# Transformer block with modulated norms, two gated feed-forwards, convolution and differential attention

A Trainium2 kernel in Tile, and a series of changes to it. Each change is traced through the code, then its result is given.

The kernel streams weight tiles by DMA into `rawp` and splits each into a rounded high part and a remainder, on the Scalar and the Vector engine. `mm3` multiplies these with split activations into PSUM banks of `accp` and `tpp`. In the second `ffn` (base 96) `stage_a` and the `AHEAD_2` loop first leave partial sums of chunks 0 to 13 in `parts`; the `REST_2` groups then finish all 22 chunks, some as pairs through `pair_first`, which forms Strassen-like combinations for the last block of rows. A finished chunk passes `finish`, a crossbar transpose and `joined`, which writes its `aT` tile for the down projection. `after_tiles` and `tick` place deferred work after a number of weight tiles, while semaphores and slot waits are generated from the tile accesses.

## The inputs

The reference program's inputs, by name, type and shape:

~~~text
x: float32 [1, 256, 2048]
c: float32 [1, 2048]
positions: int32 [1, 256]
w_ada: float32 [1, 2048, 18432]
b_ada: float32 [1, 18432]
ffn1_norm: float32 [1, 2048]
ffn1_w_gu: float32 [1, 2048, 11264]
ffn1_w_down: float32 [1, 5632, 2048]
mix_norm: float32 [1, 2048]
w_in: float32 [1, 2048, 5120]
q_norm: float32 [1, 64]
k_norm: float32 [1, 64]
lambda_q1: float32 [1, 64]
lambda_k1: float32 [1, 64]
lambda_q2: float32 [1, 64]
lambda_k2: float32 [1, 64]
subln: float32 [1, 128]
conv_w: float32 [1, 31, 1024]
conv_b: float32 [1, 1024]
conv_ln_g: float32 [1, 1024]
conv_ln_b: float32 [1, 1024]
w_out: float32 [1, 2048, 2048]
ffn2_norm: float32 [1, 2048]
ffn2_w_gu: float32 [1, 2048, 11264]
ffn2_w_down: float32 [1, 5632, 2048]
~~~

## The kernel

This version passes the check below. Parts that the changes do not touch are left out, as marked.

~~~python
from collections import deque
from contextlib import ExitStack, nullcontext
import numpy as np
import concourse.bass as bass
import concourse.tile as tile
from concourse import mybir
from concourse._compat import with_exitstack
F32 = mybir.dt.float32
F32R = mybir.dt.float32r
BF16 = mybir.dt.bfloat16
I32 = mybir.dt.int32
U16 = mybir.dt.uint16
AF = mybir.ActivationFunctionType
ALU = mybir.AluOpType
AX = mybir.AxisListType
P = 128
D = 2048
S = 256
NT = 2
KT = 16
F = 5632
NCH = 22
NFT = 44
H = 8
DH = 64
CK = 31
UNITS = 3
PRE = 3
DVE_COLS = 2
SOONER = 150
AHEAD = 3
EXT = (1,) * 8 + (2,) * 4 + (3,) * 3
LOADS = [(0,), (1,), (2, 3), (4, 5), (6, 7)] + [(c,) for c in range(8, NCH)]
BY_TILE = 5
X_BEHIND = 2
AGAIN = [4, 5, 6]
EARLY = [[3, 8, 9], [4, 5, 6], [7, 10, 11], [12, 13, 14]]
EARLY_3 = [13, 14]
DUE = ((8, 4), (16, 6), (22, 8), (57, 16), (108, 24), (151, 32))
TAPS = (6, 5, 6, 6, 6, 6, 8, 6, 6, 6)
TAPS_OUT = 12
WIDE = tuple(range(CK - 9, CK - 1))
SEVEN = (3, 5, 8, 10, 13, 15, 17)
KEPT = 7
CROSSBAR = {0: False, 96: True}
AHEAD_2 = (1,) * 6 + (2,) * 4 + (3,) * 4
REST_2 = (6, 10, 14, 7, 0, 11, 16, 8, 2, 12, 18, 9, 4, 20, 13)
PAIRS_2 = (0, 2, 4, 14, 16, 18, 20)
ROOM_2 = (2, 2, 2, 1, 0, 0, 0)
RMS_EPS = 1e-6
LN_EPS = 1e-5
LAM_INIT = 0.8 - 0.6 * float(np.exp(-0.3 * 0))
NEG = -1e30
_COLS = {}
def _cols():
    pos = 0
    for name, n in (("c", KT), ("bada", 144), ("ident", P), ("n1", 16), ("nm", 16), ("n2", 16), ("convw", 8 * CK),
                    ("convb", 8), ("lng", 8), ("lnb", 8), ("subln", 1), ("qn", DH), ("kn", DH), ("lam", 4 * DH),
                    ("inv", 32), ("mask", P)):
        _COLS[name] = (pos, n)
        pos += n
    return pos
NCOLS = _cols()
@with_exitstack
def block_kernel(ctx: ExitStack, tc: tile.TileContext, x_in, pos_in, w_ada, small, w_gu1, w_dn1,
                 w_in, w_out, w_gu2, w_dn2, out):
    nc = tc.nc
    const = ctx.enter_context(tc.tile_pool(name="const", bufs=1))
    cbp = ctx.enter_context(tc.tile_pool(name="cbp", bufs=1))
    blkp = ctx.enter_context(tc.tile_pool(name="blkp", bufs=32))
    rawp = ctx.enter_context(tc.tile_pool(name="rawp", bufs=4))
    whp = ctx.enter_context(tc.tile_pool(name="whp", bufs=4))
    wlp = ctx.enter_context(tc.tile_pool(name="wlp", bufs=4))
    tmpp = ctx.enter_context(tc.tile_pool(name="tmpp", bufs=6))
    smp = ctx.enter_context(tc.tile_pool(name="smp", bufs=8))
    dramp = ctx.enter_context(tc.tile_pool(name="dramp", bufs=1, space=bass.MemoryType.DRAM))
    accp = ctx.enter_context(tc.tile_pool(name="accp", bufs=6, space=bass.MemoryType.PSUM))
    tpp = ctx.enter_context(tc.tile_pool(name="tpp", bufs=2, space=bass.MemoryType.PSUM))
    uid = [0]
    def nm(s):
        uid[0] += 1
        return f"{s}_{uid[0]}"
    def blk(shape, dtype=F32):
        return blkp.tile(shape, dtype, tag="blk", name=nm("blk"))
    def tmp(shape, dtype=F32):
        return tmpp.tile(shape, dtype, tag="tmp", name=nm("tmp"))
    def sm(shape, tag="sm"):
        return smp.tile(shape, F32, tag=tag, name=nm(tag))
    def acc_tile(shape=(P, 512)):
        return accp.tile(list(shape), F32, tag="acc", name=nm("acc"))
    def tp_tile(shape=(P, 512)):
        return tpp.tile(list(shape), F32, tag="tp", name=nm("tp"))
    cst = const.tile([P, NCOLS], F32, name="cst")
    pos_i = const.tile([P, NT], I32, name="pos_i")
    xb = [[blk([P, 1024]) for _ in range(2)] for _ in range(NT)]
    def xs(n, t):
        return xb[t][n // 2][:, n % 2 * 512:n % 2 * 512 + 512]
    first_cols = _COLS["nm"][0]
    nc.sync.dma_start(out=cst[:, :first_cols], in_=small[:, :first_cols])
    def load_x(t):
        for h in range(2):
            ld = nc.sync.dma_start(out=xb[t][h], in_=x_in[t * P:(t + 1) * P, h * 1024:(h + 1) * 1024])
        return ld
    load_x(0)
    def col(name):
        p0, n = _COLS[name]
        return cst[:, p0:p0 + n]
    ident = col("ident")
    c_col = const.tile([P, KT], F32, name="c_col")
    identb = const.tile([P, P], BF16, name="identb")
    maskb = const.tile([P, P], BF16, name="maskb")
    half = const.tile([P, 8], F32, name="half")
    nc.gpsimd.memset(half, -0.5)
    nc.scalar.activation(out=c_col, in_=col("c"), func=AF.Silu)
    c_bc = cbp.tile([P, D], F32, tag="c_bc", name="c_bc")
# ... lines 116 to 121 left out
    def rstd_of(ss, n, count, eps):
        nc.vector.tensor_scalar(out=ss, in0=ss, scalar1=1.0 / count, scalar2=eps, op0=ALU.mult, op1=ALU.add)
        nc.gpsimd.tensor_tensor(out=ss, in0=ss, in1=half[:, :n], op=ALU.pow)
    bg = deque()
    def fill(n):
        while n > 0 and bg:
            units, fn = bg.popleft()
            fn()
            n -= units
    def drain():
        fill(1000)
    later = []
    def after_tiles(n, fn):
        later.append([n, fn])
    def tick():
        for e in later:
            e[0] -= 1
        while later and later[0][0] <= 0:
            later.pop(0)[1]()
    def flush():
        while later:
            later.pop(0)[1]()
    ada_cols = {}
    def ada(j):
        g = j // 8
        if g not in ada_cols:
            ada_cols[g] = const.tile([P, 8], F32, name=f"ada{g}")
        raw = rawp.tile([P, D], F32, tag="raw", name=nm("raw"))
# ... lines 150 to 158 left out
    def ada_until(j):
        while ada_next[0] < j:
            ada(ada_next[0])
            ada_next[0] += 1
# ... lines 163 to 178 left out
    scales = const.tile([P, 3 * KT], F32, name="scales")
    def modulation(base, k, norm):
        if (base, k) not in mods and base > 0:
# ... lines 182 to 184 left out
            G = scales[:, base // 3 + k0:base // 3 + k0 + 4]
# ... lines 186 to 189 left out
        elif (base, k) not in mods:
# ... lines 191 to 193 left out
            G = scales[:, base // 3 + k:base // 3 + k + 1]
# ... lines 195 to 198 left out
    def first_modulation():
        ada_cols[0] = const.tile([P, 8], F32, name="ada0")
# ... lines 201 to 216 left out
    def gate(base, scale):
# ... lines 218 to 223 left out
        def rest():
            tp = tp_tile()
            nc.tensor.transpose(tp[:KT, :P], g, ident)
            row = tmp([KT, P])
            nc.scalar.copy(out=row, in_=tp[:KT, :P])
            line = dramp.tile([KT, P], F32, name=nm("gate_line"))
            nc.sync.dma_start(out=line, in_=row)
            for pr in range(2):
                b = blk([P, 2, 512])
                src = line[8 * pr:8 * pr + 8, :].rearrange("k p -> (k p)").partition_broadcast(P)
                nc.sync.dma_start(out=b.rearrange("p a b -> p (a b)"), in_=src)
                res.extend((b[:, 0, :], b[:, 1, :]))
        after_tiles(1, rest)
        return res
    w_dma = [None]
    def w_tile(src, held=False, ks=(0, 4), small_raw=False):
        k0, n = ks[0], ks[1] - ks[0]
        src = src.rearrange("p (k n) -> p k n", k=4)
        if not small_raw:
            raw = rawp.tile([P, 4, 512], F32, tag="raw", name=nm("raw"))
            w_dma[0] = nc.sync.dma_start(out=raw[:, :n, :], in_=src[:, k0:k0 + n, :])
        views = {}
        for h in range(0, n, 2):
            m = min(2, n - h)
            if small_raw:
                part = blk([P, 2, 512])
                w_dma[0] = nc.sync.dma_start(out=part[:, :m, :], in_=src[:, k0 + h:k0 + h + m, :])
                rw = part[:, :m, :]
            else:
                rw = raw[:, h:h + m, :]
            hi = blk([P, 2, 512], F32R) if held else whp.tile([P, 2, 512], F32R, tag="whi", name=nm("whi"))
            nc.scalar.copy(out=hi[:, :m, :], in_=rw)
            lo = blk([P, 2, 512], F32R) if held else wlp.tile([P, 2, 512], F32R, tag="wlo", name=nm("wlo"))
            nc.vector.tensor_sub(out=lo[:, :m, :], in0=rw, in1=hi[:, :m, :].bitcast(F32))
            for j in range(m):
                views[k0 + h + j] = (hi[:, j, :], lo[:, j, :])
        return lambda j: views[j]
    def w_first(cs, held):
        n = len(cs)
        raw = blk([P, 2, 512])
        w_dma[0] = nc.sync.dma_start(out=raw[:, :n, :], in_=w_gu1[cs[0]:cs[0] + n, 0].rearrange("c p n -> p c n")[:, :, :512])
        hi = blk([P, 2, 512], F32R) if held else whp.tile([P, 2, 512], F32R, tag="whi", name=nm("whi"))
        lo = blk([P, 2, 512], F32R) if held else wlp.tile([P, 2, 512], F32R, tag="wlo", name=nm("wlo"))
        def split():
            nc.scalar.copy(out=hi[:, :n, :], in_=raw[:, :n, :])
            nc.vector.tensor_sub(out=lo[:, :n, :], in0=raw[:, :n, :], in1=hi[:, :n, :].bitcast(F32))
        return [lambda j, i=i: (hi[:, i, :], lo[:, i, :]) for i in range(n)], split
    def mm3(acc, a, w, start, stop, lo_last=False, more=False):
        ah, al = a
# ... lines 273 to 280 left out
    def behind(t):
        return tc.issue_after(last_mm[0].ins) if t else nullcontext()
    def mm_tile(accs, w, act, k0, start, stop, ts=(0, 1), ks=(0, 4), more=False):
        for j in range(*ks):
            for t in ts:
                last_mm[0] = mm3(accs[t], act(k0 + j, t), w(j), start and j == ks[0], stop and j == ks[1] - 1,
                                 more=more)
        tick()
    def split_from_psum(tp, hi, lo):
        nc.scalar.copy(out=hi, in_=tp)
        nc.vector.tensor_sub(out=lo, in0=tp, in1=hi.bitcast(F32))
    def square_sum(n, t, dst, vec=False):
        q = tmp([P, 512])
# ... lines 294 to 298 left out
    class Norm:
        def __init__(self, base, norm, ss_, dve_cols=2):
            self.base, self.norm, self.ss, self.dve_cols = base, norm, ss_, dve_cols
            self.r = [None] * NT
            self.hh, self.hl = [None] * 4, [None] * 4
            self.done = set()
            self.open = {}
        def rstd(self, t):
            r = sm([P, 1], "rstd")
            nc.vector.tensor_reduce(out=r, in_=self.ss[:, t, :], axis=AX.X, op=ALU.add)
            rstd_of(r, 1, D, RMS_EPS)
            self.r[t] = r
        def begin(self, kb, t, vec):
# ... lines 312 to 321 left out
        def transposed(self, xn):
            tp = tp_tile((P, 4, P))
            for j in range(4):
                nc.tensor.transpose(tp[:, j, :], xn[:, j * P:(j + 1) * P], ident)
            return tp, tmp([P, 4, P])
        def tile(self, src, hf, dst):
            k, ts = dst
            G, SH = modulation(self.base, k, self.norm)
            hi = self.hh[k // 4][:, k % 4, ts]
            nc.scalar.activation(out=hi, in_=src, func=AF.Identity, scale=G, bias=SH)
            nc.vector.tensor_scalar(out=hf, in0=src, scalar1=G, scalar2=SH, op0=ALU.mult, op1=ALU.add)
            self.last = nc.vector.tensor_sub(out=self.hl[k // 4][:, k % 4, ts], in0=hf, in1=hi.bitcast(F32))
        def begin_first(self):
            self.hh[0], self.hl[0] = blk([P, 4, S], F32R), blk([P, 4, S], F32R)
            tps = [tp_tile((P, 2, S)) for _ in range(2)]
            self.raws = [tps[j // 2][:, j % 2, :] for j in range(4)]
        def begin_sums(self, t):
            self.done.add((0, t))
            for n in range(4):
                square_sum(n, t, self.ss, n % 2 == 1)
            self.rstd(t)
        def begin_norm(self, t):
            self.xn = tmp([P, 512])
            nc.scalar.activation(out=self.xn, in_=xs(0, t), func=AF.Identity, scale=self.r[t])
        def begin_transposes(self, t):
            for j in range(4):
                nc.tensor.transpose(self.raws[j][:, t * P:(t + 1) * P], self.xn[:, j * P:(j + 1) * P], ident)
        def piece(self, kb, t, fine=False):
            if (kb, t) in self.done:
                return
            self.done.add((kb, t))
            xn = self.begin(kb, t, fine)
            if fine:
                tp, hf = self.transposed(xn)
                for j in range(4):
                    self.tile(tp[:, j, :], hf[:, j, :], (4 * kb + j, slice(t * P, (t + 1) * P)))
                return
            self.open[kb, t] = xn
            after_tiles(1, lambda: self.complete(kb, t))
        def complete(self, kb, t):
            if (kb, t) not in self.open:
                return
            tp, hf = self.transposed(self.open.pop((kb, t)))
            hi = self.hh[kb][:, :, t * P:(t + 1) * P]
            lo = self.hl[kb][:, :, t * P:(t + 1) * P]
            for j in range(4):
                G, SH = modulation(self.base, 4 * kb + j, self.norm)
                if j < self.dve_cols:
                    nc.vector.tensor_scalar(out=hf[:, j, :], in0=tp[:, j, :], scalar1=G, scalar2=SH, op0=ALU.mult,
                                            op1=ALU.add)
                else:
                    nc.scalar.activation(out=hf[:, j, :], in_=tp[:, j, :], func=AF.Identity, scale=G, bias=SH)
            nc.scalar.copy(out=hi, in_=hf)
            nc.vector.tensor_sub(out=lo, in0=hf, in1=hi.bitcast(F32))
        def act(self, k, t):
            self.complete(k // 4, t)
            sl_ = (slice(None), k % 4, slice(t * P, (t + 1) * P))
            return self.hh[k // 4][sl_], self.hl[k // 4][sl_]
    HOLD = 3
    HOLD_DN = 3
    def down_strassen(w_dn, aT, a_act, gate_of, evac_last, share, pend, finish):
        order = ((0, 0), (0, 1), (1, 0), (1, 1))
        kept = {}
        in_c_bc = cbp.tile([P, 2, 2, 4, P], F32R, tag="c_bc", name="in_c_bc")
        def sums_of(c):
# ... lines 387 to 399 left out
            if keep:
                if i < 2:
                    sp = in_c_bc[:, i]
                else:
                    sp = blk([P, 2, 4, P], F32R)
                hi, lo = sp[:, 0], sp[:, 1]
            else:
                hi, lo = tmp([P, 4, P], F32R), tmp([P, 4, P], F32R)
            nc.scalar.copy(out=hi, in_=q)
            nc.vector.tensor_sub(out=lo, in0=q, in1=hi.bitcast(F32))
            res = [(hi[:, i], lo[:, i]) for i in range(4)]
            if keep:
                kept[c] = res
            return res
        def split(src, n):
            hi = whp.tile([P, 2, 512], F32R, tag="whi", name=nm("whi"))
            lo = wlp.tile([P, 2, 512], F32R, tag="wlo", name=nm("wlo"))
            nc.scalar.copy(out=hi[:, :n, :], in_=src)
            nc.vector.tensor_sub(out=lo[:, :n, :], in0=src, in1=hi[:, :n, :].bitcast(F32))
            return [(hi[:, i, :], lo[:, i, :]) for i in range(n)]
        gbc = None
        todo = []
        plain = [acc_tile() for _ in range(4)]
        for np_ in range(2):
            seven = [None] * 4
            held = []
            def place(i, np_=np_):
                t, n = order[i][0], 2 * np_ + order[i][1]
                return t, n, xs(n, t)
# ... lines 429 to 433 left out
            def store(i, place=place):
                t, n, xt = place(i)
                nc.sync.dma_start(out=out[t * P:(t + 1) * P, n * 512:(n + 1) * 512], in_=xt)
            for c in range(NCH):
# ... lines 438 to 441 left out
                if c in SEVEN:
                    raw = rawp.tile([P, 4, 512], F32, tag="raw", name=nm("raw"))
                    nc.sync.dma_start(out=raw, in_=w_dn[np_, c].rearrange("p (k n) -> p k n", k=4))
                    s1, s2, s3, s4 = sums_of(c)
                    (b11,) = split(raw[:, 0:1, :], 1)
                    b21, b22 = split(raw[:, 2:4, :], 2)
                    nc.vector.tensor_sub(out=raw[:, 0:2, :], in0=raw[:, 1:4:2, :], in1=raw[:, 0:2, :])
                    t1, t3 = split(raw[:, 0:2, :], 2)
                    nc.vector.tensor_sub(out=raw[:, 3, :], in0=raw[:, 3, :], in1=raw[:, 0, :])
                    nc.vector.tensor_sub(out=raw[:, 2, :], in0=raw[:, 2, :], in1=raw[:, 3, :])
                    t4, t2 = split(raw[:, 2:4, :], 2)
                    go, end = c == SEVEN[0], c == SEVEN[-1]
                    if go:
# ... lines 455 to 472 left out
                        def step_1(u=u, p5=p5):
                            nc.vector.tensor_add(out=u[1], in0=p5, in1=u[4])
                        def step_2(u=u, p7=p7):
                            nc.vector.tensor_add(out=u[2], in0=p7, in1=u[4])
                        def step_3(u=u, p5=p5):
                            nc.vector.tensor_add(out=u[3], in0=p5, in1=u[2])
                        def add(i, u=u):
                            t, n, xt = place(i)
                            nc.vector.tensor_mul(out=u[i], in0=u[i], in1=gbc[n])
                            nc.vector.tensor_add(out=xt, in0=xt, in1=u[i])
# ... lines 483 to 504 left out
            if np_ == 0:
# ... lines 506 to 516 left out
                continue
            assert not todo
            for i, (t, n) in enumerate(order):
                with tc.issue_after(last_mm[0].ins) if i else nullcontext():
                    for c, w in held:
                        for k in range(2):
                            last_mm[0] = mm3(plain[i], a_act(2 * c + k, t), w(2 * k + n), False,
                                             c == NCH - 1 and k == 1)
                if i < 3:
                    final(i, plain[i])
# ... lines 527 to 529 left out
    def pair_sums(hh, hl):
        res = []
        for j in range(2):
# ... lines 533 to 540 left out
            nc.vector.tensor_sub(out=q[:, 3], in0=a12, in1=q[:, 1])
            hi, lo = keep[:, 0], keep[:, 1]
            nc.scalar.copy(out=hi, in_=q)
            nc.vector.tensor_sub(out=lo, in0=q, in1=hi.bitcast(F32))
            res.append([(hi[:, i], lo[:, i]) for i in range(4)])
        return res
    def pair_first(w_gu, c, pc, act, sums, banks, room):
        raws = []
        for n in range(2):
            raw = rawp.tile([P, 4, 512], F32, tag="raw", name=nm("raw"))
            w_dma[0] = nc.sync.dma_start(out=raw, in_=w_gu[c + n, pc].rearrange("p (k n) -> p k n", k=4))
            raws += [raw[:, 0:2, :], raw[:, 2:4, :]]
        b11, b21, b12, b22 = raws
        c11, c21, c12, c22 = banks
        def split(src, own=False):
            hi = blk([P, 2, 512], F32R) if own else whp.tile([P, 2, 512], F32R, tag="whi", name=nm("whi"))
            lo = blk([P, 2, 512], F32R) if own else wlp.tile([P, 2, 512], F32R, tag="wlo", name=nm("wlo"))
            nc.scalar.copy(out=hi, in_=src)
            nc.vector.tensor_sub(out=lo, in0=src, in1=hi.bitcast(F32))
            return hi, lo
        def times(acc, a, w, start=False):
            for j in range(2):
                mm3(acc, a(j), (w[0][:, j, :], w[1][:, j, :]), start and j == 0, j == 1, more=not start)
        def kept(acc):
            u = tmp([P, 512])
            nc.scalar.copy(out=u, in_=acc)
            return u
        k0 = 4 * pc
        t2 = blk([P, 2, 512])
        nc.vector.tensor_sub(out=b12, in0=b12, in1=b11)
        nc.vector.tensor_sub(out=t2, in0=b22, in1=b12)
        times(c22, lambda j: act(k0 + j, 0), split(b11, room > 0), True)
        u11 = kept(c22)
        nc.vector.tensor_sub(out=b11, in0=t2, in1=b11)
        times(c12, lambda j: sums[j][0], split(b12, room > 1), True)
        u22 = kept(c12)
        times(c22, lambda j: sums[j][1], split(t2))
        u12 = kept(c22)
        nc.vector.tensor_sub(out=t2, in0=b21, in1=t2)
        times(c21, lambda j: act(k0 + 2 + j, 1), split(t2), True)
        times(c11, lambda j: act(k0 + 2 + j, 0), split(b21), True)
        times(c22, lambda j: sums[j][2], split(b11))
        u21 = kept(c22)
        times(c12, lambda j: sums[j][3], split(b22))
        tick()
        tick()
        return [u11, u21, u12, u22]
    xd = dramp.tile([P, NT, 2, 1024], F32, name="x_kept")
    def spill(i):
        if i < 2 * NT:
            nc.sync.dma_start(out=xd[:, i // 2, i % 2], in_=xb[i // 2][i % 2])
    def fetch(h):
        for t in range(NT):
            xb[t][h] = blk([P, 1024])
            nc.sync.dma_start(out=xb[t][h], in_=xd[:, t, h])
    def ffn(st, w_gu, w_dn, gate_base, ada_a, ada_b, nxt, again, early, early_3):
        base = st.base
        act = st.act
        rows = [0]
        def ada_a_share(n):
            rows[0] += n
            if base == 0:
                ada_due(rows[0])
            else:
                ada_share(ada_a[0] * n / 4, ada_a[1])
        parts = [None] * NCH
        last_part = [None]
        def stage_a(c, w, accs, ts, n=4):
            mm_tile(accs, w, act, 0, True, True, ts, (0, n))
            if parts[c] is None:
                parts[c] = blk([P, NT, 512])
            for t in ts:
                last_part[0] = nc.scalar.copy(out=parts[c][:, t, :], in_=accs[t])
        def pieces(after=None):
            for kb in range(1, 4 if after and not any(e < 4 for e in ext) else 3):
                if ada_next[0] >= base + 8 * kb + 8:
                    with tc.issue_after(after.ins) if after else nullcontext():
                        for t in range(NT):
                            st.piece(kb, t)
        ext = [4] * NCH
        start_of = [0] * NCH
        if not st.done:
# ... lines 623 to 634 left out
            def begin_ready():
                while begun[0] < 4 and base + 2 * begun[0] + 2 <= ada_next[0]:
                    st.tile(st.raws[begun[0]], tmp([P, S]), (begun[0], slice(0, S)))
                    begun[0] += 1
# ... lines 639 to 654 left out
            def first(t):
                st.tile(st.raws[0][:, t * P:(t + 1) * P], tmp([P, P]), (0, slice(t * P, (t + 1) * P)))
# ... lines 657 to 663 left out
            with tc.manual_schedule(engines={mybir.EngineType.Activation, mybir.EngineType.DVE, mybir.EngineType.PE}):
# ... lines 665 to 677 left out
                first(1)
                with tc.issue_after(last_load.ins):
                    ada_due(rows[0])
                modulation(base, 1, st.norm)
                products(4, 0)
                for i in range(BY_TILE):
# ... lines 684 to 686 left out
                    if i == 3:
                        begin_ready()
            for i in range(BY_TILE, len(LOADS) + AHEAD):
                if i < len(LOADS):
                    if i > BY_TILE:
                        with tc.issue_after(st.last.ins):
                            load(i)
                    with tc.issue_after(w_dma[0].ins), tc.issue_after(st.last.ins):
                        ada_a_share(ext[LOADS[i][0]] * len(LOADS[i]))
                        begin_ready()
                if i >= BY_TILE + AHEAD:
                    cs = LOADS[i - AHEAD]
                    assert begun[0] >= ext[cs[0]]
                    for c in cs:
                        stage_a(c, ws[c], [acc_tile() for _ in range(NT)], (0, 1), ext[c])
                    pieces()
        else:
            first = [(c, w_tile(w_gu[c, 0], c > 0), [acc_tile() for _ in range(NT)]) for c in range(3)]
            for t in range(NT):
                for c, w, accs in first:
                    stage_a(c, w, accs, (t,))
            with tc.issue_after(st.last.ins):
                ada_a_share(12)
            for c, n in enumerate(AHEAD_2):
                start_of[c] = n
                if c < 3:
                    continue
                accs = [acc_tile() for _ in range(NT)]
                for pc in range(n):
                    ada_until(base + 8 * pc + 8)
                    pieces(last_part[0] if ada_next[0] >= base + 32 else None)
                    w = w_tile(w_gu[c, pc])
                    mm_tile(accs, w, act, 4 * pc, pc == 0, pc == n - 1)
                    ada_a_share(4)
                    pieces(last_part[0] if ada_next[0] >= base + 32 else None)
                parts[c] = blk([P, NT, 512])
                for t in range(NT):
                    last_part[0] = nc.scalar.copy(out=parts[c][:, t, :], in_=accs[t])
                spill(c - 6 if c >= 6 else 9)
        def segments(c, first, last):
            left = [(0, (ext[c], 4))] if first == 0 and ext[c] < 4 else []
            return left + [(pc, (0, 4)) for pc in range(max(first, 1) if base == 0 else first, last)]
        def add_part(c, accs):
            for t in range(NT):
                nc.vector.tensor_add(out=parts[c][:, t, :], in0=accs[t], in1=parts[c][:, t, :])
        for g in again:
            n = 4 - ext[g]
            w = w_tile(w_gu[g, 0], False, (ext[g], 4))
            accs = [acc_tile() for _ in range(NT)]
            mm_tile(accs, w, act, 0, True, True, (0, 1), (ext[g], 4))
            ext[g] = 4
            add_part(g, accs)
            ada_a_share(n)
            pieces(last_part[0])
        for i_g, g in enumerate(early):
            if nxt is norm_m and i_g == 0:
                with tc.issue_after(w_dma[0].ins):
                    nc.sync.dma_start(out=cst[:, first_cols:], in_=small[:, first_cols:])
                    nc.sync.dma_start(out=pos_i, in_=pos_in)
            accs, begun_ = {}, {}
            for c in g:
                accs[c] = [acc_tile() for _ in range(NT)]
                begun_[c] = ext[c] < 4
                if ext[c] < 4:
                    w = w_tile(w_gu[c, 0], False, (ext[c], 4))
                    mm_tile(accs[c], w, act, 0, True, False, (0, 1), (ext[c], 4))
                    ada_a_share(4 - ext[c])
                    ext[c] = 4
                    pieces(last_part[0])
            for c in g:
                upto = 3 if c in early_3 else 2
                for pc in range(1, upto):
                    ada_until(base + 8 * pc + 8)
                    pieces(last_part[0])
                    w = w_tile(w_gu[c, pc])
                    mm_tile(accs[c], w, act, 4 * pc, pc == 1 and not begun_[c], pc == upto - 1)
                    ada_a_share(4)
                add_part(c, accs[c])
                start_of[c] = upto
        aT = [None] * NCH
        def finish(c, accs, us=None):
            p = parts[c] or blk([P, NT, 512])
            m = tmp([P, NT, 256]) if CROSSBAR[base] else p[:, :, 256:]
            for t in range(NT):
                gu = p[:, t, :] if us or parts[c] else accs[t]
                if us or parts[c]:
                    nc.vector.tensor_add(out=gu, in0=accs[t], in1=us[t] if us else gu)
                nc.scalar.activation(out=p[:, t, :256], in_=gu[:, :256], func=AF.Silu)
                nc.vector.tensor_mul(out=m[:, t, :], in0=p[:, t, :256], in1=gu[:, 256:])
            if CROSSBAR[base]:
                planes, turned = p[:, 0, :].bitcast(U16), p[:, 1, :].bitcast(U16)
                nc.scalar.copy(out=planes.rearrange("p (b f) -> p b f", b=2),
                               in_=m.rearrange("p t f -> p (t f)").bitcast(U16).rearrange("p (f b) -> p b f", b=2))
            def rest():
                if CROSSBAR[base]:
                    nc.sync.dma_start_transpose(out=turned.rearrange("p (j s) -> p j s", s=P), in_=planes)
                    after_tiles(2, joined)
                    return
                tp = tp_tile((P, 2, S))
                for t in range(NT):
                    for i in range(2):
                        nc.tensor.transpose(tp[:, i, t * P:(t + 1) * P], m[:, t, i * P:(i + 1) * P], ident)
                halves(tp)
            def joined():
                src = p[:, 0, :].rearrange("p (i t s) -> p i t s", i=2, t=NT)
                nc.scalar.copy(out=src.bitcast(U16).rearrange("p i t (s b) -> p b t i s", b=2),
                               in_=turned.rearrange("p (b t i s) -> p b t i s", b=2, t=NT, i=2))
                halves(src.rearrange("p i t s -> p i (t s)"))
            def halves(src):
                a = blk([P, 2, 2, S], F32R)
                split_from_psum(src, a[:, 0], a[:, 1])
                aT[c] = a
            after_tiles(1, rest)
        groups = [[0, 1, 2]] + [[c] for c in range(3, NCH)] if base == 0 else [[c] for c in REST_2]
        pend = []
        pairs = 0
        for i_g, g in enumerate(groups):
            if base > 0 and i_g == 1:
                ada_until(base + 32)
                pieces(last_part[0])
                for t in range(NT):
                    st.complete(3, t)
                sums = pair_sums(st.hh[3], st.hl[3])
            if base > 0 and g[0] in PAIRS_2:
                c = g[0]
                banks = [acc_tile(), acc_tile()]
                banks += [tp_tile(), tp_tile()] if pairs % 2 else [acc_tile(), acc_tile()]
                pairs += 1
                us = pair_first(w_gu, c, 3, act, sums, banks, ROOM_2[pairs - 1])
                for pc in range(start_of[c], 3):
                    for n in range(2):
                        w = w_tile(w_gu[c + n, pc])
                        mm_tile(banks[2 * n:2 * n + 2], w, act, 4 * pc, False, pc == 2, more=True)
                        ada_share(ada_b[0], ada_b[1])
                        while pend:
                            finish(*pend.pop(0))
                        if parts[c] and pc == start_of[c]:
                            for t in range(NT):
                                u = parts[c + n][:, t, :]
                                nc.vector.tensor_add(out=u, in0=us[2 * n + t], in1=u)
                                us[2 * n + t] = u
                for n in range(2):
                    pend.append((c + n, banks[2 * n:2 * n + 2], us[2 * n:2 * n + 2]))
                continue
            accs = {c: [acc_tile() for _ in range(NT)] for c in g}
            for i, (pc, ks) in enumerate(segments(g[0], start_of[g[0]], 4)):
                ada_until(base + 8 * pc + 8)
                pieces(last_part[0])
                for c in g:
                    w = w_tile(w_gu[c, pc], False, ks)
                    mm_tile(accs[c], w, act, 4 * pc, i == 0, pc == 3, (0, 1), ks)
                    ext[c] = 4
                    if len(g) > 1:
                        ada_a_share(ks[1] - ks[0])
                        pieces(last_part[0])
                    else:
                        ada_share(ada_b[0], ada_b[1])
                    if i == 0:
                        while pend:
                            finish(*pend.pop(0))
            for c in g:
                pend.append((c, accs[c]))
        def a_act(k, t):
            a = aT[k // 2]
            return a[:, 0, k % 2, t * P:(t + 1) * P], a[:, 1, k % 2, t * P:(t + 1) * P]
# ... lines 852 to 904 left out
    nlam = const.tile([P, 1], F32, name="nlam")
    sl = const.tile([P, 1], F32, name="sl")
    lsum = const.tile([P, 2], F32, name="lsum")
    def attention_constants():
        nc.vector.tensor_copy(out=identb, in_=ident)
        nc.vector.tensor_copy(out=maskb, in_=col("mask"))
        pos_f = const.tile([P, NT], F32, name="pos_f")
        nc.vector.tensor_copy(out=pos_f, in_=pos_i)
        ang = const.tile([P, NT, 32], F32, name="ang")
# ... lines 914 to 939 left out
        for name, sc in (("qn", 0.125), ("kn", 1.0)):
            g = col(name)
            gc = const.tile([P, NT, DH], F32, name=f"gc_{name}")
            gs = const.tile([P, NT, DH], F32, name=f"gs_{name}")
# ... lines 944 to 995 left out
        def rest():
            tp = tp_tile((P, 2, S))
            for t in range(NT):
                for i in range(2):
                    nc.tensor.transpose(tp[:, i, t * P:(t + 1) * P], us[t][:, i * P:(i + 1) * P], ident)
            uT[cc] = blk([P, 2, S])
            nc.scalar.copy(out=uT[cc], in_=tp)
            if cc % 2:
                for i in range(2):
                    bg.append((0, lambda i=i: conv_tap(cc, i, CK - 1)))
                for j in WIDE:
                    bg.append((3, lambda j=j: conv_wide(cc // 2, j)))
            for j in reversed(range(CK)):
                for i in range(2):
                    if j not in WIDE and not (cc % 2 and j == CK - 1):
                        bg.append((1, lambda i=i, j=j: conv_tap(cc, i, j)))
        after_tiles(1, rest)
    qT, kz, vv, rq_of = {}, {}, {}, {}
    def qk_chunk(name, g, accs):
# ... lines 1015 to 1023 left out
        def transposed(t, A):
            tp = tp_tile((P, 4, P))
            Af = A.rearrange("p h d -> p (h d)")
            for i in range(4):
                nc.tensor.transpose(tp[:, i, :], Af[:, i * P:(i + 1) * P], ident)
            ts = slice(t * P, (t + 1) * P)
            if name == "q":
                nc.scalar.copy(out=dst[:, :, ts], in_=tp)
            else:
                nc.scalar.copy(out=dst[0][:DH, :, ts], in_=tp[:DH])
                nc.scalar.copy(out=dst[1][DH:, :, ts], in_=tp[DH:])
        for t in range(NT):
# ... lines 1036 to 1043 left out
            A = tmp([P, 8, DH])
            nc.vector.tensor_mul(out=A, in0=a3, in1=gc[:, t, :].unsqueeze(1).to_broadcast([P, 8, DH]))
            B = tmp([P, 8, DH])
# ... lines 1047 to 1056 left out
    def v_chunk(g, accs):
        v = blk([P, NT, 512])
        for t in range(NT):
            nc.scalar.copy(out=v[:, t, :], in_=accs[t])
        vv[g] = v
# ... lines 1062 to 1090 left out
        def rest():
            tp = tp_tile((P, 2, P))
            for kb in range(nk):
                nc.tensor.transpose(tp[:, kb, :], pr[:, 0, kb * P:(kb + 1) * P], ident)
            if hh_ == 0:
                aTs_of[g, qb] = blk([P, 4, 2, P])
            nc.scalar.copy(out=aTs_of[g, qb][:, hh_, :nk, :], in_=tp[:, :nk, :])
            aTs_done.add((g, qb, hh_))
# ... lines 1099 to 1119 left out
            def rest():
                tp2 = tp_tile((P, 4, P))
                for i in range(4):
                    nc.tensor.transpose(tp2[:, i, :], on[:, i, :], ident)
                if mh[g] is None:
                    mh[g], ml[g] = blk([P, 4, S], F32R), blk([P, 4, S], F32R)
                ts = slice(qb * P, (qb + 1) * P)
                hi = mh[g][:, :, ts]
                nc.scalar.activation(out=hi, in_=tp2, func=AF.Identity, scale=sl)
                nc.vector.scalar_tensor_tensor(out=ml[g][:, :, ts], in0=tp2, scalar=sl, in1=hi.bitcast(F32),
                                               op0=ALU.mult, op1=ALU.subtract)
                m_parts[g] += 1
# ... lines 1132 to 1153 left out
        def sooner(stage, arg):
            with tc.high_priority(offset=SOONER):
                stage(arg)
        def stage1():
            summed = channel_mean(ytile)
            after_tiles(1, lambda: sooner(stage2, summed))
# ... lines 1160 to 1250 left out
    def m_act(k, t):
        return mh[k // 4][:, k % 4, t * P:(t + 1) * P], ml[k // 4][:, k % 4, t * P:(t + 1) * P]
    def evac_out(n, accs, ts=(0, 1)):
        for t in ts:
            m = tmp([P, 512])
            nc.vector.tensor_mul(out=m, in0=accs[t], in1=gbc[n])
            nc.vector.tensor_add(out=xs(n, t), in0=xs(n, t), in1=m)
            square_sum(n, t, norm2.ss)
    accs = {}
    def out_tile(n, pc, w, start, stop):
        if start:
            accs[n] = [acc_tile() for _ in range(NT)]
        mm_tile(accs[n], w, m_act, 4 * pc, start, stop)
    gbc = None
    for i, (n, pc) in enumerate([(n, pc) for pc in range(4) for n in range(3)]):
        w = w_tile(w_out[n, pc])
        if i == 0:
            fill(put_off)
            attention_step(len(probs) + len(avq))
        if i < 2:
            fill(TAPS_OUT)
        if i == 2:
            drain()
            conv_ln()
            gbc = gate(80, 1.0)
        while m_parts[pc] < NT:
            later.pop(0)[1]()
        if pc == 3:
            ada_share(1.0, 108)
        out_tile(n, pc, w, pc == 0, pc == 3)
    flush()
    out_tile(3, 0, w_tile(w_out[3, 0]), True, False)
    held = [(pc, w_tile(w_out[3, pc], True)) for pc in range(1, 4)]
    for n in range(3):
        evac_out(n, accs[n])
    ada_until(104)
    for t in range(NT):
        with behind(t):
            for pc, w in held:
                mm_tile(accs[3], w, m_act, 4 * pc, False, pc == 3, (t,))
        evac_out(3, accs[3], (t,))
        norm2.piece(0, t, True)
    ffn(norm2, w_gu2, w_dn2, 128, (0.75, 128), (0.32, 144), None, [], [], [])
def _f(a):
    return np.ascontiguousarray(a)
def _layout(inputs):
    g = {k: np.asarray(v) for k, v in inputs.items()}
    def cols(v, n):
        return v.reshape(n, P).T
    order = []
    for sh, sc, gt in ((0, 1, 2), (3, 4, 5), (6, 7, 8)):
        for k in range(KT):
            order += [(sc, k), (sh, k)]
        order += [(gt, k) for k in range(KT)]
    rows = [m * KT + k for m, k in order]
    w_ada = g["w_ada"][0].T.reshape(144, P, D)[rows]
    b_ada = g["b_ada"][0].reshape(144, P)[rows].T
    def rep(v):
        return np.broadcast_to(v.reshape(1, -1), (P, v.size))
    inv = (10000.0 ** (-np.arange(0, DH, 2, dtype=np.float64) / DH)).astype(np.float32)
    mask = np.where(np.arange(P)[None, :] <= np.arange(P)[:, None], 0.0, NEG).astype(np.float32)
    conv_w = g["conv_w"][0].T.reshape(8, P, CK).transpose(1, 0, 2).reshape(P, 8 * CK)
    parts = {
        "c": cols(g["c"][0], KT), "bada": b_ada, "n1": cols(g["ffn1_norm"][0], 16), "nm": cols(g["mix_norm"][0], 16),
        "n2": cols(g["ffn2_norm"][0], 16), "convw": conv_w, "convb": cols(g["conv_b"][0], 8),
        "lng": cols(g["conv_ln_g"][0], 8), "lnb": cols(g["conv_ln_b"][0], 8), "subln": cols(g["subln"][0], 1),
        "qn": rep(g["q_norm"][0]), "kn": rep(g["k_norm"][0]),
        "lam": rep(np.concatenate([g["lambda_q1"][0], g["lambda_k1"][0], g["lambda_q2"][0], g["lambda_k2"][0]])),
        "inv": rep(inv), "ident": np.eye(P, dtype=np.float32), "mask": mask,
    }
    small = np.concatenate([parts[n] for n in _COLS], axis=1)
    def tiles(w, cols_list):
        k = w.shape[0]
        w4 = w.reshape(k // 512, 4, P, -1)
        res = np.empty((len(cols_list), k // 512, P, 4, 512), w.dtype)
        for i, cl in enumerate(cols_list):
            o = 0
            for a, b in cl:
                res[i, :, :, :, o:o + b - a] = w4[..., a:b].transpose(0, 2, 1, 3)
                o += b - a
        return res.reshape(len(cols_list), k // 512, P, 2048)
    gu = [[(256 * c, 256 * c + 256), (F + 256 * c, F + 256 * c + 256)] for c in range(NCH)]
    dn = [[(512 * n, 512 * n + 512)] for n in range(4)]
    wi = [[(3072 + 256 * c, 3328 + 256 * c), (4096 + 256 * c, 4352 + 256 * c)] for c in range(4)]
    for m, hg in ((0, 0), (1, 0), (0, 1), (1, 1), (2, 0), (2, 1)):
        wi.append([(1024 * m + 512 * hg, 1024 * m + 512 * hg + 512)])
    return {
        "x": _f(g["x"][0]), "positions": _f(g["positions"][0].reshape(NT, P).T),
        "w_ada": _f(w_ada), "small": _f(small),
        "w_gu1": tiles(g["ffn1_w_gu"][0], gu), "w_dn1": tiles(g["ffn1_w_down"][0], dn),
        "w_in": tiles(g["w_in"][0], wi), "w_out": tiles(g["w_out"][0], dn),
        "w_gu2": tiles(g["ffn2_w_gu"][0], gu), "w_dn2": _f(g["ffn2_w_down"][0].reshape(NCH, 2, P, 2, 2, 512).transpose(3, 0, 2, 1, 4, 5)
                    .reshape(2, NCH, P, 2048)),
    }
def kernel(**inputs):
# ... lines 1346 to 1349 left out
    for name, a in _layout(inputs).items():
        arrays[f"in_{name}_dram"] = a
        args.append(nc.dram_tensor(f"in_{name}_dram", a.shape, mybir.dt.from_np(a.dtype), kind="ExternalInput").ap())
    o = nc.dram_tensor("out_0_dram", (S, D), F32, kind="ExternalOutput").ap()
# ... lines 1354 to 1358 left out
~~~

## The check

Each version is built for the chip and then run in the instruction-level simulator with its race detector on. The run must end, and the outputs must be finite and agree with the reference within bounds. A version can fail by a data race (a PSUM bank conflict among them), a semaphore race, a deadlock, NaN or inf, wrong values, a read of memory that it has not written, or a refusal by the build. The simulator fills memory that was never written with NaN and refuses most reads of bytes that still belong to an earlier tile. Tile gives a tile its slot at its first write; tiles of one tag take their slots in the order in which the code first writes them, while other ready work may be reordered; a deadlock over slots is found when the kernel is built.

## Change 1, to the kernel above

~~~diff
--- before.py
+++ after.py
@@ -569,10 +569,10 @@
         t2 = blk([P, 2, 512])
         nc.vector.tensor_sub(out=b12, in0=b12, in1=b11)
         nc.vector.tensor_sub(out=t2, in0=b22, in1=b12)
-        times(c22, lambda j: act(k0 + j, 0), split(b11, room > 0), True)
+        times(c22, lambda j: act(k0 + j, 0), split(b11, room), True)
         u11 = kept(c22)
         nc.vector.tensor_sub(out=b11, in0=t2, in1=b11)
-        times(c12, lambda j: sums[j][0], split(b12, room > 1), True)
+        times(c12, lambda j: sums[j][0], split(b12, room), True)
         u22 = kept(c12)
         times(c22, lambda j: sums[j][1], split(t2))
         u12 = kept(c22)
@@ -812,7 +812,7 @@
                 banks = [acc_tile(), acc_tile()]
                 banks += [tp_tile(), tp_tile()] if pairs % 2 else [acc_tile(), acc_tile()]
                 pairs += 1
-                us = pair_first(w_gu, c, 3, act, sums, banks, ROOM_2[pairs - 1])
+                us = pair_first(w_gu, c, 3, act, sums, banks, pairs < len(PAIRS_2))
                 for pc in range(start_of[c], 3):
                     for n in range(2):
                         w = w_tile(w_gu[c + n, pc])
~~~

The change turns `room` into a flag, so the first six `pair_first` calls put both the `b11` and `b12` splits in `blk` tiles, and the seventh puts neither there. Two things are to be checked: whether `blkp`'s 32 slots hold these tiles beside the live `aT`, `parts` and `sums` in the fourth to sixth calls, and whether `whp` and `wlp` serve every split left to them.

Before the groups there are 14 `parts` tiles, chunks 0 to 13. A finished chunk exchanges its tile for `a = blk([P, 2, 2, S], F32R)`, so these keep 14 slots. `hh` and `hl` add 8 and `sums` 2, a `keep` tile for each `j`. The sixth pair in `REST_2` is chunk 4. By then chunks 14 to 17 hold 4 `aT` tiles, and `finish` of 18 and 19, run after the first `mm_tile` of chunk 9's group, has taken 2 more. That is 30; `t2` takes the 31st slot and the `hi` of `split(b11, room)` the 32nd.

Its `lo`, written by `nc.vector.tensor_sub(out=lo, in0=src, in1=hi.bitcast(F32))`, finds no slot. `hi` is freed by the `c22` matmuls, which need `lo`. `t2` waits for the rewrite of `b11`, which follows `lo`. Chunks 18 and 19 wait for `joined`, whose `a` tiles come behind `lo`. The call's two `raw` tiles stay held, `w_tile` loads fill the other two, and the next load waits as well.

`whp` and `wlp` have four slots each; the five splits left to them are freed product by product. The circle over `blk` remains.

Verdict: it deadlocks.

Result: the version deadlocked.

~~~text
DeadlockException: Deadlock detected!
Tile blk_2271_12261 (needed by I-12263, InstTensorTensor from kernel.py::559) is waiting for a slot of tag 'blk' of pool 'blkp' (bufs=32); all of that tag's slots are held by blk_1657_9042, blk_1658_9043, blk_1711_9334, blk_1720_9377, blk_1721_9378, blk_1724_9383, blk_1786_9722, blk_1801_9803, blk_1802_9804, blk_1876_10215, blk_1877_10216, blk_1880_10221, blk_1898_10323, blk_1901_10333, blk_1942_10514, blk_1960_10632, blk_2013_10888, blk_2014_10892, blk_2037_11048, blk_2078_11234, blk_2079_11238, blk_2097_11356, blk_2151_11616, blk_2152_11620, blk_2175_11777, blk_2215_11960, blk_2216_11964, bl [cut]
[cut]
~~~

## Change 2, to the kernel above

~~~diff
--- before.py
+++ after.py
@@ -44,9 +44,8 @@
 KEPT = 7
 CROSSBAR = {0: False, 96: True}
 AHEAD_2 = (1,) * 6 + (2,) * 4 + (3,) * 4
-REST_2 = (6, 10, 14, 7, 0, 11, 16, 8, 2, 12, 18, 9, 4, 20, 13)
-PAIRS_2 = (0, 2, 4, 14, 16, 18, 20)
-ROOM_2 = (2, 2, 2, 1, 0, 0, 0)
+REST_2 = (0, 1, 14, 2, 6, 16, 3, 7, 10, 18, 4, 8, 11, 20, 5, 9, 12, 13)
+PAIRS_2 = (14, 16, 18, 20)
 RMS_EPS = 1e-6
 LN_EPS = 1e-5
 LAM_INIT = 0.8 - 0.6 * float(np.exp(-0.3 * 0))
@@ -569,10 +568,10 @@
         t2 = blk([P, 2, 512])
         nc.vector.tensor_sub(out=b12, in0=b12, in1=b11)
         nc.vector.tensor_sub(out=t2, in0=b22, in1=b12)
-        times(c22, lambda j: act(k0 + j, 0), split(b11, room > 0), True)
+        times(c22, lambda j: act(k0 + j, 0), split(b11, room), True)
         u11 = kept(c22)
         nc.vector.tensor_sub(out=b11, in0=t2, in1=b11)
-        times(c12, lambda j: sums[j][0], split(b12, room > 1), True)
+        times(c12, lambda j: sums[j][0], split(b12, room), True)
         u22 = kept(c12)
         times(c22, lambda j: sums[j][1], split(t2))
         u12 = kept(c22)
@@ -812,7 +811,7 @@
                 banks = [acc_tile(), acc_tile()]
                 banks += [tp_tile(), tp_tile()] if pairs % 2 else [acc_tile(), acc_tile()]
                 pairs += 1
-                us = pair_first(w_gu, c, 3, act, sums, banks, ROOM_2[pairs - 1])
+                us = pair_first(w_gu, c, 3, act, sums, banks, pairs < len(PAIRS_2))
                 for pc in range(start_of[c], 3):
                     for n in range(2):
                         w = w_tile(w_gu[c + n, pc])
~~~

The change reorders `REST_2`, cuts `PAIRS_2` to four pairs, and replaces `ROOM_2` by a flag that is true for all pairs but the last. Two things are to be checked: whether `blkp`'s 32 slots suffice when the first three pairs keep both splits in `blk`, and whether every chunk reaches `finish` once, with `sums` set before the first pair.

Eight `hh`/`hl` blocks, 2 `sums` tiles and one tile for each of chunks 0 to 13 make 24 `blk` slots. Pair 14 adds `t2` and four split tiles: 29. Chunks 14 and 15 are joined in chunk 6's group, so pair 16 starts from 26 and reaches 31. Pair 18 starts from 28; `t2` and the `b11` split make 31, the `hi` of `b12` is the 32nd, and its `lo` takes a slot that the `c22` matmuls of `b11` free. Those matmuls need nothing written later. Pair 20 starts from 30 and adds only `t2`, its splits being in `whp` and `wlp`. Once pair 20 is done, `hh[0]`, `hl[0]` and `sums` have no reader left, which gives 4 slots to chunks 20 and 21.

`REST_2` names 0 to 13 once each and 14, 16, 18, 20 as pairs, whose `pend.append` covers `c + n`, so all 22 chunks enter `pend` once. The next group's first `mm_tile` is followed by their `finish`, except for 13, which stays last as in the kernel above. `sums` is set at `i_g == 1`, and the first pair is index 2. Both places hold.

Verdict: it passes the check.

Result: the version passed the check.

## Change 3, on top of change 2

~~~diff
--- before.py
+++ after.py
@@ -44,8 +44,8 @@
 KEPT = 7
 CROSSBAR = {0: False, 96: True}
 AHEAD_2 = (1,) * 6 + (2,) * 4 + (3,) * 4
-REST_2 = (0, 1, 14, 2, 6, 16, 3, 7, 10, 18, 4, 8, 11, 20, 5, 9, 12, 13)
-PAIRS_2 = (14, 16, 18, 20)
+REST_2 = (6, 10, 14, 7, 0, 11, 16, 8, 2, 12, 18, 9, 4, 20, 13)
+PAIRS_2 = (0, 2, 4, 14, 16, 18, 20)
 RMS_EPS = 1e-6
 LN_EPS = 1e-5
 LAM_INIT = 0.8 - 0.6 * float(np.exp(-0.3 * 0))
~~~

The change restores the seven-pair `REST_2` and `PAIRS_2`, while `room` stays a flag that is true for all pairs but the last. Two things are to be checked: whether `blkp`'s 32 slots hold both splits of the fourth to sixth pairs beside the live `aT`, `parts` and `sums`, and whether `start_of` and `parts` agree for both chunks of each pair.

The restored `REST_2` runs pairs 14, 0, 16, 2, 18, 4, 20. Chunks 0 to 13 own one `blk` tile each, `parts` before `joined` and `aT` after it: 14. `hh` and `hl` own 8, `sums` 2. Beside the fourth and fifth pairs, chunks 14 to 17 hold one each, which makes 28; `t2` and the `b11` split reach 31, and `b12` can reuse what the `b11` product frees. Before the sixth pair, chunk 9's group runs `finish` for 18 and 19, which makes 30.

In that call, for chunk 4, `t2` and `hi` of `split(b11, room)` fill slots 31 and 32, because `pairs < len(PAIRS_2)` is 6 < 7. The `lo` in `nc.vector.tensor_sub(out=lo, in0=src, in1=hi.bitcast(F32))` waits. Freeing `hi` takes the `c22` matmuls, which read `lo`; freeing `t2` takes the new `b11`, which must follow that read of the old one; `joined` of 18 and 19 writes its `a` tiles behind `lo`. Two `raw` slots stay with the call, later `w_tile` loads occupy the other two, and a further load waits.

`start_of` and `parts` do agree: 0 to 5 start at 1 with `parts`, 14 to 21 at 0 without. The slot circle alone stops the build.

Verdict: it deadlocks.

Result: the version deadlocked.

~~~text
DeadlockException: Deadlock detected!
Tile blk_2271_12261 (needed by I-12263, InstTensorTensor from kernel.py::558) is waiting for a slot of tag 'blk' of pool 'blkp' (bufs=32); all of that tag's slots are held by blk_1657_9042, blk_1658_9043, blk_1711_9334, blk_1720_9377, blk_1721_9378, blk_1724_9383, blk_1786_9722, blk_1801_9803, blk_1802_9804, blk_1876_10215, blk_1877_10216, blk_1880_10221, blk_1898_10323, blk_1901_10333, blk_1942_10514, blk_1960_10632, blk_2013_10888, blk_2014_10892, blk_2037_11048, blk_2078_11234, blk_2079_11238, blk_2097_11356, blk_2151_11616, blk_2152_11620, blk_2175_11777, blk_2215_11960, blk_2216_11964, bl [cut]
[cut]
~~~

## Change 4, to the kernel above

This one passes the check and is taken as given; a later change starts from it.

~~~diff
--- before.py
+++ after.py
@@ -44,9 +44,9 @@
 KEPT = 7
 CROSSBAR = {0: False, 96: True}
 AHEAD_2 = (1,) * 6 + (2,) * 4 + (3,) * 4
-REST_2 = (6, 10, 14, 7, 0, 11, 16, 8, 2, 12, 18, 9, 4, 20, 13)
-PAIRS_2 = (0, 2, 4, 14, 16, 18, 20)
-ROOM_2 = (2, 2, 2, 1, 0, 0, 0)
+REST_2 = (0, 1, 14, 2, 6, 16, 3, 7, 10, 18, 4, 8, 11, 20, 5, 9, 12, 13)
+PAIRS_2 = (14, 16, 18, 20)
+ROOM_2 = (2, 2, 1, 0)
 RMS_EPS = 1e-6
 LN_EPS = 1e-5
 LAM_INIT = 0.8 - 0.6 * float(np.exp(-0.3 * 0))
@@ -236,6 +236,13 @@
         after_tiles(1, rest)
         return res
     w_dma = [None]
+    last_hi, last_lo = [None], [None]
+    put_by = []
+    def behind_splits(fn):
+        def run():
+            with tc.issue_after(last_hi[0].ins), tc.issue_after(last_lo[0].ins):
+                fn()
+        put_by.append(run)
     def w_tile(src, held=False, ks=(0, 4), small_raw=False):
         k0, n = ks[0], ks[1] - ks[0]
         src = src.rearrange("p (k n) -> p k n", k=4)
@@ -252,11 +259,13 @@
             else:
                 rw = raw[:, h:h + m, :]
             hi = blk([P, 2, 512], F32R) if held else whp.tile([P, 2, 512], F32R, tag="whi", name=nm("whi"))
-            nc.scalar.copy(out=hi[:, :m, :], in_=rw)
+            last_hi[0] = nc.scalar.copy(out=hi[:, :m, :], in_=rw)
             lo = blk([P, 2, 512], F32R) if held else wlp.tile([P, 2, 512], F32R, tag="wlo", name=nm("wlo"))
-            nc.vector.tensor_sub(out=lo[:, :m, :], in0=rw, in1=hi[:, :m, :].bitcast(F32))
+            last_lo[0] = nc.vector.tensor_sub(out=lo[:, :m, :], in0=rw, in1=hi[:, :m, :].bitcast(F32))
             for j in range(m):
                 views[k0 + h + j] = (hi[:, j, :], lo[:, j, :])
+        while put_by:
+            put_by.pop(0)()
         return lambda j: views[j]
     def w_first(cs, held):
         n = len(cs)
@@ -302,7 +311,7 @@
             self.r = [None] * NT
             self.hh, self.hl = [None] * 4, [None] * 4
             self.done = set()
-            self.open = {}
+            self.open, self.turned = {}, {}
         def rstd(self, t):
             r = sm([P, 1], "rstd")
             nc.vector.tensor_reduce(out=r, in_=self.ss[:, t, :], axis=AX.X, op=ALU.add)
@@ -357,11 +366,17 @@
                     self.tile(tp[:, j, :], hf[:, j, :], (4 * kb + j, slice(t * P, (t + 1) * P)))
                 return
             self.open[kb, t] = xn
-            after_tiles(1, lambda: self.complete(kb, t))
+            after_tiles(1, lambda: self.complete(kb, t) if self.base < 96 else self.turn(kb, t))
+        def turn(self, kb, t):
+            if (kb, t) in self.open:
+                self.turned[kb, t] = self.transposed(self.open.pop((kb, t)))
+                behind_splits(lambda: self.complete(kb, t))
         def complete(self, kb, t):
-            if (kb, t) not in self.open:
+            if (kb, t) in self.open:
+                self.turned[kb, t] = self.transposed(self.open.pop((kb, t)))
+            if (kb, t) not in self.turned:
                 return
-            tp, hf = self.transposed(self.open.pop((kb, t)))
+            tp, hf = self.turned.pop((kb, t))
             hi = self.hh[kb][:, :, t * P:(t + 1) * P]
             lo = self.hl[kb][:, :, t * P:(t + 1) * P]
             for j in range(4):
@@ -780,7 +795,7 @@
             def rest():
                 if CROSSBAR[base]:
                     nc.sync.dma_start_transpose(out=turned.rearrange("p (j s) -> p j s", s=P), in_=planes)
-                    after_tiles(2, joined)
+                    after_tiles(2, lambda: behind_splits(joined))
                     return
                 tp = tp_tile((P, 2, S))
                 for t in range(NT):
~~~

## Change 5, on top of change 4

~~~diff
--- before.py
+++ after.py
@@ -44,7 +44,7 @@
 KEPT = 7
 CROSSBAR = {0: False, 96: True}
 AHEAD_2 = (1,) * 6 + (2,) * 4 + (3,) * 4
-REST_2 = (0, 1, 14, 2, 6, 16, 3, 7, 10, 18, 4, 8, 11, 20, 5, 9, 12, 13)
+REST_2 = (0, 1, 2, 3, 4, 5, 6, 7, 8, 9, 10, 11, 12, 14, 16, 18, 20, 13)
 PAIRS_2 = (14, 16, 18, 20)
 ROOM_2 = (2, 2, 1, 0)
 RMS_EPS = 1e-6
@@ -370,7 +370,7 @@
         def turn(self, kb, t):
             if (kb, t) in self.open:
                 self.turned[kb, t] = self.transposed(self.open.pop((kb, t)))
-                behind_splits(lambda: self.complete(kb, t))
+                after_tiles(1, lambda: behind_splits(lambda: self.complete(kb, t)))
         def complete(self, kb, t):
             if (kb, t) in self.open:
                 self.turned[kb, t] = self.transposed(self.open.pop((kb, t)))
@@ -816,7 +816,7 @@
         pend = []
         pairs = 0
         for i_g, g in enumerate(groups):
-            if base > 0 and i_g == 1:
+            if base > 0 and i_g == 10:
                 ada_until(base + 32)
                 pieces(last_part[0])
                 for t in range(NT):
@@ -1305,7 +1305,7 @@
                 mm_tile(accs[3], w, m_act, 4 * pc, False, pc == 3, (t,))
         evac_out(3, accs[3], (t,))
         norm2.piece(0, t, True)
-    ffn(norm2, w_gu2, w_dn2, 128, (0.75, 128), (0.32, 144), None, [], [], [])
+    ffn(norm2, w_gu2, w_dn2, 128, (0.75, 128), (0.6, 144), None, [], [], [])
 def _f(a):
     return np.ascontiguousarray(a)
 def _layout(inputs):
~~~

The change runs the four pairs back to back late in `REST_2`, moves `pair_sums` to group 10, delays `complete` one more tick, and raises the last `ada_b` rate. Two things are to be checked: whether `blkp`'s 32 slots cover consecutive pairs beside `aT`, `sums` and `parts[13]`, and whether `tpp` slots held in `turned` are released before the next `tp_tile` writes.

Before the pairs, `hh`/`hl` hold 8 `blk` slots, `sums` 2 and chunks 0 to 13 one each: 24. A pair's chunks reach `finish` only in the next group's loop, so pairs 14 and 16 peak at 24 + 5, pair 18 at 26 + 3 and pair 20 at 28 + 1. `finish` of 18 and 19 then makes 30, and their two `a` tiles at most 32.

`turn` fills the two `tpp` slots after one `mm_tile`; `complete` runs two `w_tile` calls later. The splits it follows reuse `whp` and `wlp` slots of the weights already multiplied before `turn`, so no waiting transpose blocks them. `act` calls `complete` itself, and block 3 is cleared before pair 16, at group 14, takes `tp` banks.

Adjacent pairs also meet in `tmpp`: pair 14 keeps 4 tiles, `u11` and `u22` of pair 16 make 6, and `u12` waits. The adds of chunk 14 in `finish` need finished banks and a `p` slot, which is free after `t2` and the own splits. They are ready work and free two tiles; chunk 15 frees two more. No circle closes.

Verdict: it passes the check.

Result: the version passed the check.

## Change 6, on top of change 2

~~~diff
--- before.py
+++ after.py
@@ -713,11 +713,11 @@
                 accs = [acc_tile() for _ in range(NT)]
                 for pc in range(n):
                     ada_until(base + 8 * pc + 8)
-                    pieces(last_part[0] if ada_next[0] >= base + 32 else None)
+                    pieces()
                     w = w_tile(w_gu[c, pc])
                     mm_tile(accs, w, act, 4 * pc, pc == 0, pc == n - 1)
                     ada_a_share(4)
-                    pieces(last_part[0] if ada_next[0] >= base + 32 else None)
+                    pieces()
                 parts[c] = blk([P, NT, 512])
                 for t in range(NT):
                     last_part[0] = nc.scalar.copy(out=parts[c][:, t, :], in_=accs[t])
~~~

The change calls `pieces()` without an instruction in the `AHEAD_2` loop, which removes its `issue_after` edges and limits that loop to blocks 1 and 2. Two things are to be checked: whether block 3 is begun and completed before `act` or `pair_sums` reads `st.hh[3]` and `st.hl[3]`, and whether `blkp`'s slots suffice when those tiles are first written in the later groups.

With no argument, `pieces` runs `kb` over `range(1, 3)`, and `AHEAD_2` has at most 3, so the loop multiplies blocks 0 to 2 only. Chunk 0 is group 0 with segments `pc` 1, 2, 3. Before its last weight, `ada_until(base + 8 * pc + 8)` reaches `base + 32` and `pieces(last_part[0])` admits `kb` 3. `mm_tile` obtains its operand through `act`, whose first line is `self.complete(k // 4, t)`, so `hh[3]` and `hl[3]` are written before that matmul. At `i_g == 1`, `st.complete(3, t)` is called for both `t` ahead of `pair_sums`. The `issue_after` edges that vanish only steer issue order; the dependencies from tile accesses stay.

When group 0 writes `hh[3]` and `hl[3]`, the six `hh`/`hl` tiles of blocks 0 to 2 and 14 `parts` hold 20 `blk` slots. Counting all four `xb` tiles, although `spill` has copied them out at chunks 6 to 9, gives 24, and the two new tiles make 26 of 32. With `sums`, and without `xb`, the first pair starts from 8 + 2 + 14 = 24 and peaks at 29 with `t2` and four split tiles. Later pairs start from the same tiles as in the version it starts from.

Verdict: it passes the check.

Result: the version passed the check.

## Change 7, to the kernel above

~~~diff
--- before.py
+++ after.py
@@ -569,10 +569,10 @@
         t2 = blk([P, 2, 512])
         nc.vector.tensor_sub(out=b12, in0=b12, in1=b11)
         nc.vector.tensor_sub(out=t2, in0=b22, in1=b12)
-        times(c22, lambda j: act(k0 + j, 0), split(b11, room > 0), True)
+        times(c22, lambda j: act(k0 + j, 0), split(b11, room), True)
         u11 = kept(c22)
         nc.vector.tensor_sub(out=b11, in0=t2, in1=b11)
-        times(c12, lambda j: sums[j][0], split(b12, room > 1), True)
+        times(c12, lambda j: sums[j][0], split(b12, room), True)
         u22 = kept(c12)
         times(c22, lambda j: sums[j][1], split(t2))
         u12 = kept(c22)
~~~

The change passes the integer `room` itself to both splits, so the fourth pair, whose `ROOM_2` entry is 1, now also puts its `b12` split in `blk` tiles. Two things are to be checked: whether `blkp`'s 32 slots hold two more tiles in that `pair_first` call, and whether every other `ROOM_2` entry gives `split` the same `own` choice as the former comparisons.

The fourth pair in `REST_2` is chunk 2. `hh`/`hl` hold 8 `blk` slots, `sums` 2, chunks 0 to 13 one each, chunks 14 and 15 their `aT` tiles, and 16 and 17 the `p` tiles from the `finish` calls in chunk 8's group: 28. `t2` and the two tiles of `split(b11, room)` make 31, as they do in the kernel above. The `hi` of `b12` is the 32nd. Its `lo` waits for a `b11` tile, which the two `mm3` calls of the first `times(c22, ...)` release. These read `act` block 3, completed by `i_g == 1`, and the `b11` split; nothing they need is written after `lo`. The slot comes, the `c12` product frees the `b12` tiles in turn, and the `a` tiles of 16 and 17, first written at the call's second `tick`, find room.

`own` is tested only for truth in `blk([P, 2, 512], F32R) if own else ...`. The entries 2, 2, 2 were true under both `room > 0` and `room > 1` and stay true; the entries 0, 0, 0 were false under both and stay false. The 1 stays true for `b11`. So only that one `b12` split moves, and both places hold.

Verdict: it passes the check.

Result: the version passed the check.
